# A change to a kernel

A Trainium2 kernel in Tile. Each change is traced through the code before it is run; then its result is given, and at the end why.

## The inputs

From the reference program:

~~~python
D_MODEL = 1024
BATCH = 1
SEQ = 512
DEPTH = 1
GRID_W = 64
EPS = 1e-6
NEG_INF = -1e30
NA_HEADS = 8
NA_HEAD_DIM = 64
NA_WIN_H = 8
NA_WIN_W = 16
NA_QBLOCK_W = 16
NA_BAND_W = NA_QBLOCK_W + NA_WIN_W
NA_WIDTH = NA_HEADS * NA_HEAD_DIM
MLA_HEADS = 8
MLA_QK_NOPE = 64
MLA_QK_ROPE = 32
MLA_V_DIM = 64
MLA_Q_LORA = 256
MLA_KV_LORA = 128
MLA_QBLOCK = 128
MLA_WIDTH = MLA_HEADS * MLA_V_DIM
ROPE_THETA = 10000.0
MIX_WIDTH = NA_WIDTH + MLA_WIDTH
D_IN = 3 * NA_WIDTH + MLA_Q_LORA + MLA_KV_LORA + MLA_QK_ROPE
D_FF = 2816
kernel_name = "hybrid_na_mla_macaron_block"
_drawn_inputs = setup_inputs
def setup_inputs(seed: int = 0) -> dict:
    key = jax.random.key(seed)
    ks = iter(jax.random.split(key, 32))
    def w(shape, fan_in):
        return jax.random.normal(next(ks), shape, jnp.float32) * (fan_in ** -0.5)
    def gain(n):
        return 1.0 + 0.05 * jax.random.normal(next(ks), (DEPTH, n), jnp.float32)
    L = DEPTH
    return {
        "x": jax.random.normal(next(ks), (BATCH, SEQ, D_MODEL), jnp.float32),
        "ffn1_pre_g": gain(D_MODEL),
        "ffn1_w_gu": w((L, D_MODEL, 2 * D_FF), D_MODEL),
        "ffn1_w_down": w((L, D_FF, D_MODEL), D_FF),
        "ffn1_post_g": gain(D_MODEL),
        "mix_pre_g": gain(D_MODEL),
        "w_in": w((L, D_MODEL, D_IN), D_MODEL),
        "na_rpb": 0.1 * jax.random.normal(next(ks), (L, NA_HEADS, 2 * NA_WIN_H - 1, 2 * NA_WIN_W - 1), jnp.float32),
        "mla_q_norm_g": gain(MLA_Q_LORA),
        "mla_w_uq": w((L, MLA_Q_LORA, MLA_HEADS * (MLA_QK_NOPE + MLA_QK_ROPE)), MLA_Q_LORA),
        "mla_kv_norm_g": gain(MLA_KV_LORA),
        "mla_w_ukv": w((L, MLA_KV_LORA, MLA_HEADS * (MLA_QK_NOPE + MLA_V_DIM)), MLA_KV_LORA),
        "na_out_norm_g": gain(NA_WIDTH),
        "mla_out_norm_g": gain(MLA_WIDTH),
        "w_out": w((L, MIX_WIDTH, D_MODEL), MIX_WIDTH),
        "mix_post_g": gain(D_MODEL),
        "ffn2_pre_g": gain(D_MODEL),
        "ffn2_w_gu": w((L, D_MODEL, 2 * D_FF), D_MODEL),
        "ffn2_w_down": w((L, D_FF, D_MODEL), D_FF),
        "ffn2_post_g": gain(D_MODEL),
    }
def setup_inputs(seed=0):
    import zlib
    import numpy as np
    out = dict(_drawn_inputs(seed))
    spreads = {}
    factors = {'ffn2_post_g': 3.595}
    for name, (base, spread) in spreads.items():
        noise = np.random.default_rng([zlib.crc32(name.encode()), seed]).standard_normal(out[name].shape)
        drawn = base * np.exp(spread * noise) if base else spread * noise
        out[name] = __import__('jax').numpy.asarray(drawn.astype(out[name].dtype))
    for name, factor in factors.items():
        out[name] = (out[name] * factor).astype(out[name].dtype)
    return out
~~~

## The kernel

This version passes the check below. Parts that the changes do not touch are left out, as marked.

~~~python
import math
from bisect import bisect_left, bisect_right
from contextlib import ExitStack
from heapq import heapify, heappop, heappush
import numpy as np
import concourse.bass as bass
import concourse.tile as tile
from concourse import mybir
from concourse._compat import with_exitstack
F32 = mybir.dt.float32
F32R = mybir.dt.float32r
AF = mybir.ActivationFunctionType
ALU = mybir.AluOpType
AX = mybir.AxisListType
P = 128
D = 1024
S = 512
NT = S // P
KD = D // P
FF = 2816
NFC = FF // P
GW = 64
GR = 8
EPS = 1e-6
NH = 8
TAIL = 3
class Ring:
    def __init__(self, items):
        self.items = items
        self.i = 0
    def get(self):
        r = self.items[self.i % len(self.items)]
        self.i += 1
        return r
class Plan:
    ahead, margin = 250, 0
    TAIL = {"ACT": 95, "DVE": 75, "POOL": 45, "PE": 176}
    LAG = {"ACT": 60, "DVE": 50, "POOL": 85, "PE": 120, "SP": 60}
    def __init__(self, tc):
        self.tc, self.ops, self.maps, self.lead = tc, [], {}, 0
        nc = tc.nc
        self.engines = {"ACT": nc.scalar, "DVE": nc.vector, "POOL": nc.gpsimd, "PE": nc.tensor, "SP": nc.sync}
    def engine(self, name):
        plan = self
        class Engine:
            def __getattr__(self, op):
                return lambda *a, **k: plan.add(name, op, a, k)
        return Engine()
    @staticmethod
    def runs(x):
        name, ap = x.tensor.name, [list(d) for d in x.ap]
        kind = name.rsplit("_", 1)[0]
        if kind in ("h1", "h2", "gd0", "gd1"):
            n = math.prod(c for _, c in ap)
            return [((kind, 0), [(x.offset, x.offset + n)])]
        if kind not in ("m32", "memr", "psum"):
            return []
        pitch, parts = ap[0]
        p0, o = divmod(x.offset, pitch)
        runs = [(o, o + 1)]
        for step, c in sorted(ap[1:], key=lambda d: abs(d[0])):
            if step == 0 or c == 1:
                continue
            lo, hi = runs[0][0], runs[-1][1]
            if abs(step) <= hi - lo:
                a, b = (0, step * (c - 1))[:: 1 if step > 0 else -1]
                runs = [(lo + a, hi + b)]
            else:
                runs = sorted((a + step * i, b + step * i) for i in range(c) for a, b in runs)
        if kind == "psum":
            return [((kind, 0), sorted({(a // 512 * 512, (b + 511) // 512 * 512) for a, b in runs}))]
        halves = [i for i in range(2) if p0 < 64 * i + 64 and p0 + parts > 64 * i]
        return [((kind, i), runs) for i in halves]
    def touch(self, n, key, lo, hi, write, deps):
        starts, pieces = self.maps.setdefault(key, ([0], [(None, ())]))
        for x in (lo, hi):
            i = bisect_right(starts, x) - 1
# ... lines 78 to 80 left out
        for i in range(bisect_left(starts, lo), bisect_left(starts, hi)):
            w, readers = pieces[i]
            if w is not None and w != n:
                deps.add(w)
            if write:
                deps.update(r for r in readers if r != n)
                pieces[i] = (n, ())
            elif not readers or readers[-1] != n:
                pieces[i] = (w, readers + (n,))
    def add(self, eng, op, a, k):
        is_ap = lambda x: hasattr(x, "ap") and hasattr(x, "offset")
        outs = [x for x in (*a[:1], k.get("out"), k.get("accum_out")) if x is not None and is_ap(x)]
        ins = [x for x in (*a[1:], *(v for n, v in k.items() if n not in ("out", "accum_out"))) if is_ap(x)]
        n, deps = len(self.ops), set()
        for x in ins:
# ... lines 96 to 102 left out
        cols = max(math.prod(c for _, c in list(x.ap)[1:]) for x in outs[:1] + ins)
        kind = lambda x: x.tensor.name.rsplit("_", 1)[0]
        size = math.prod(c for _, c in list(outs[0].ap))
        big = [x for x in ins if math.prod(c for _, c in list(x.ap)[1:]) > 1]
# ... lines 107 to 115 left out
        else:
# ... lines 117 to 121 left out
            fix += 90 * (AF.Exp in a) + 1280 * (cols == 1 and (AF.Exp in a or AF.Silu in a)) + 45 * (op == "scalar_tensor_tensor")
            if k.get("accum_out") is not None:
                fix += 195 if eng == "ACT" else 75
            busy = fix + per * cols - tail
            in_psum = sum(kind(x) == "psum" for x in big + outs)
            lock = in_sb > 1 or in_sb and (eng == "POOL" or not in_psum and eng == "DVE")
        self.ops.append((eng, op, a, k, deps, busy, tail, lock, dma, self.lead))
    def place(self, prio, back):
        ops, n = self.ops, len(self.ops)
        left, after = self.left[back][:], self.after[back]
# ... lines 132 to 137 left out
        for i in range(n):
            if not left[i]:
                heappush(soon[ops[i][0]], (0.0, prio[i], i))
        done = 0
        while done < n:
# ... lines 143 to 157 left out
            if lk:
                s = max(s, lock)
                lock = s + busy
            if e == "PE" and not back:
                if s > idle + 1900:
                    warm = s + 3400
# ... lines 164 to 183 left out
            else:
                end = s + busy + (0 if back else tail)
            start[i] = s if not back else -(end if xfer else s + busy)
            done += 1
            for j in after[i]:
                same = ops[j][0] == e and not xfer
                est[j] = max(est[j], s + busy if same else end + (self.LAG[e] + ops[j][6] if back else self.LAG[ops[j][0]]))
                left[j] -= 1
                if not left[j]:
                    heappush(soon[ops[j][0]], (est[j], prio[j], j))
            self.span = max(free.values())
        return start
    def issue(self, rounds=6):
        n = len(self.ops)
        f = [[] for _ in range(n)]
        b = [list(o[4]) for o in self.ops]
        for j, d in enumerate(b):
            for i in d:
                f[i].append(j)
        self.after = f, b
        self.left = [len(x) for x in b], [len(x) for x in f]
        prio, best = list(range(n)), None
        for r in range(rounds):
            start = self.place(prio, 0)
            if best is None or self.span < best[0]:
                best = self.span, start
            late = self.place([-s for s in start], 1)
            prio = [p - o[9] for p, o in zip(late, self.ops)]
        for i in sorted(range(n), key=lambda i: (best[1][i], i)):
            eng, op, a, k = self.ops[i][:4]
            r = getattr(self.engines[eng], op)(*a, **k)
            self.tc.keep_in_program_order(r)
def r_(ap):
    return ap.bitcast(F32R)
@with_exitstack
def hybrid_block(ctx, tc, A, out):
    nc = tc.nc
    plan = Plan(tc)
    ACT, DVE, POOL, PE, SP = (plan.engine(e) for e in ("ACT", "DVE", "POOL", "PE", "SP"))
    NCOL, N32 = 53184, 14144
    sb = ctx.enter_context(tc.tile_pool(name="sb", bufs=1))
    pp = ctx.enter_context(tc.tile_pool(name="pp", bufs=1, space=bass.MemoryType.PSUM))
    dp = ctx.enter_context(tc.tile_pool(name="dp", bufs=1, space=bass.MemoryType.DRAM))
    m32 = sb.tile([P, N32], F32, name="m32")
    mem = sb.tile([P, NCOL - N32], F32R, name="memr").bitcast(F32)
    at = [0, 0]
    psum = pp.tile([P, 8 * 512], F32, name="psum")
    h1 = dp.tile([S, D], F32, name="h1")
    h2 = dp.tile([S, D], F32, name="h2")
    gd = [dp.tile([NFC * P, S], F32, name=f"gd{i}") for i in range(2)]
    def bank(i, n=512):
        return psum[:, i * 512 : i * 512 + n]
    def new(n):
        at[0] += n
        assert at[0] <= N32
        return m32[:, at[0] - n : at[0]]
    def newr(n):
        at[1] += n
        assert at[1] <= NCOL - N32
        return mem[:, at[1] - n : at[1]]
    ident = new(P)
    tokt = new(NT * 64).rearrange("p (n c) -> p n c", n=NT)
    gout = new(8)
    ones = new(2)
    ors = [new(8) for _ in range(2)]
    nhalf = new(1)
    zero = new(1)
    stat = Ring([new(8) for _ in range(24)])
    raws = Ring([new(1024) for _ in range(3)])
    his = Ring([newr(1024) for _ in range(4)])
    los = Ring([newr(1024) for _ in range(4)])
    big = new(5248)
    gbuf, scr = big[:, :2048], big[:, 2048:]
    def cut(n, k, o=0):
        return Ring([scr[:, o + i * n : o + (i + 1) * n] for i in range(k)])
    tmps = cut(1024, 3)
    sqr = scr[:, 2688:3200]
    bst = Ring([new(8) for _ in range(8)])
    gbs = Ring([gbuf[:, :1024], gbuf[:, 1024:]])
    hall = new(4096)
    h = [hall[:, n * 1024 : (n + 1) * 1024] for n in range(NT)]
    tbl = h[3][:, 512:]
    mask = h[2][:, 512:768]
    tts = [new(1024)]
    R0 = at[1]
    def reg(o, n):
        assert R0 + o + n <= NCOL - N32
        return mem[:, R0 + o : R0 + o + n]
    xb = [0, 4096]
    def xt(k, t0, t1):
        out = []
        for a in range(2):
            o = a * 2048 + k * 256
            if t1 <= 256 or t0 >= 256:
                out.append(reg(xb[t0 // 256] + o + t0 % 256, t1 - t0))
            else:
                v = reg(xb[0] + o, 256)
                out.append(bass.AP(tensor=v.tensor, offset=v.offset, ap=[v.ap[0], [xb[1] - xb[0], 2], [1, 256]]))
        return out
    DVE.memset(nhalf, -0.5)
    DVE.memset(ones, 1.0)
    DVE.memset(zero, 0.0)
    def load_g(name, n=1024):
        t = gbs.get()
        v = A[name]
        SP.dma_start(t[:, :n], bass.AP(tensor=v.tensor, offset=v.offset, ap=[[0, P], [1, n]]))
        return t
    def split(dst_hi, dst_lo, src, eng=DVE):
        ACT.copy(r_(dst_hi), src)
        n = src.shape[-1]
        for c in [slice(i, i + 512) for i in range(0, n, 512)] if eng is POOL else [slice(0, n)]:
            eng.tensor_tensor(r_(dst_lo[..., c]), src[..., c], dst_hi[..., c], ALU.subtract)
    def fetch(src, n=1024):
        raw = raws.get()[:, :n]
        SP.dma_start(raw, src)
        return raw
    def load_w(src, n=1024, eng=DVE, raw=None, to=None):
        raw = fetch(src, n) if raw is None else raw
        hi, lo = to or (his.get()[:, :n], los.get()[:, :n])
        split(hi, lo, raw, eng)
        return hi, lo
    def mm(ps, a, b, start, stop):
        return PE.matmul(ps, r_(a), r_(b), start=start, stop=stop, skip_group_check=True)
    def mm3(ps, a, b, start, stop):
        mm(ps, a[0], b[0], start, False)
        mm(ps, a[0], b[1], False, False)
        mm(ps, a[1], b[0], False, stop)
    def rstd(ms, st=stat):
        r = st.get()[:, 0:1]
        POOL.tensor_tensor(r, ms, nhalf, ALU.pow)
        return r
    def row_rms(src, scratch, scale, eps, st=stat):
        s = st.get()
        ACT.activation(scratch, src, AF.Square, scale=scale, accum_out=s[:, 0:1])
        DVE.tensor_scalar(s[:, 1:2], s[:, 0:1], eps, None, ALU.add)
        return rstd(s[:, 1:2], st)
    def norm(n, g, t=None, sq=None, st=stat):
        t = tmps.get() if t is None else t
        r = row_rms(h[n], t if sq is None else sq, 1.0 / 32, EPS, st)
        DVE.scalar_tensor_tensor(t, h[n], r, g, ALU.mult, ALU.mult)
        return t
    def put_xT(n, t, banks, raw=None):
        for hf in range(2):
            b = bank(banks[hf])
# ... lines 328 to 336 left out
            ]
            split(d[0], d[1], bv)
            if raw is not None:
                ACT.copy(raw[:, hf * 512 : hf * 512 + 512], b)
    def ffn(w_gu, w_dn, gpost, on_tile, L, first, resid, mid_tile=None, rs=None):
        direct, steps = L["direct"], L["steps"]
        gdr = gd[0 if rs is not None else 1].rearrange("(c p) t -> c p t", p=P)
        ws = {}
        def load_gu(c):
            for u in range(2):
                i = 2 * c + u
                hi, lo = load_w(w_gu[i], **L["own"].get(i, {}))
                ws[c, u] = (hi.rearrange("p (k j) -> p k j", k=KD), lo.rearrange("p (k j) -> p k j", k=KD))
        def gate_up(cs, spans, nxt):
            pb = {(c, u): bank((4 + 2 * c + u) % 8) for c in cs for u in range(2)}
            for i, (t0, t1) in enumerate(spans):
                for c in cs:
                    order = [(k, u) for u in range(2) for k in range(KD)]
                    for k, u in sorted(order) if c in by_k else order:
                        wh, wl = ws[c, u]
                        mm3(pb[c, u][:, t0:t1], (wh[:, k, :], wl[:, k, :]), xt(k, t0, t1),
                            k == 0 and i == 0, k == KD - 1 and i == len(spans) - 1)
            nxt()
            for c in cs:
                tm = L["tmp"].get()
                sil, g = tm[:, :512], tm[:, 512:]
                if rs is None:
                    ACT.activation(sil, pb[c, 0], AF.Silu)
                else:
                    DVE.tensor_tensor(sil, pb[c, 0], rs, ALU.mult)
                    ACT.activation(sil, sil, AF.Silu)
                    DVE.tensor_tensor(sil, sil, rs, ALU.mult)
                DVE.tensor_tensor(g, pb[c, 1], sil, ALU.mult)
                SP.dma_start(gdr[c], g)
        sums, sets = L["sums"], L["sets"]
# ... lines 372 to 374 left out
        A_ = {}
        def operands(c):
            m = sets[0 if c == direct else (NFC - 1 - c) % 3]
            sm = sums[L["order"](c)]
            if not raw4:
                o = raws.i % 3
                raw4.append(Ring([raws.items[o], tts[0], raws.items[(o + 1) % 3], raws.items[(o + 2) % 3]]))
            S1, S2, S3, S4 = (sm[:, 512 * i : 512 * i + 512] for i in range(4))
            rg, ru = raw4[0].get(), raw4[0].get()
# ... lines 384 to 399 left out
        def winograd(c):
# ... lines 401 to 403 left out
            B = L["B"]
            def prod(ps, i, b):
                ah, al_ = A_[c][i]
                bh, bl = (v.rearrange("p (k t) -> p k t", k=4) for v in B[b])
                for k in range(4):
                    ks = slice(k * P, k * P + P)
                    mm3(ps, (ah[:, ks], al_[:, ks]), (bh[:, k, :], bl[:, k, :]), k == 0, k == 3)
# ... lines 411 to 420 left out
            G, U = gates.get(), ups.get()
# ... lines 422 to 435 left out
        def after(c):
            if 0 < c < direct - 1:
                load_gu(c + 1)
            for f in steps.get(c, ()):
                f()
            if c == direct - 1:
                operands(direct)
# ... lines 443 to 459 left out
        c0, n_pairs, n_first = L["pairs"]
# ... lines 461 to 468 left out
        def load_gT(c):
            raw = half_g.get()
            SP.dma_start(raw, gdr[c])
            m = slots[c]
            gT[c] = (m[:, :512], m[:, 512:])
            split(m[:, :512], m[:, 512:], raw)
        half_g = Ring([gbuf[:, 1024:1536], gbuf[:, 1536:], tts[0][:, :512], tts[0][:, 512:]])
        def down(c, n, w, first, last, hfs=(0, 1)):
            t = slice(n * P, (n + 1) * P)
            for (a, b) in ((0, 0), (0, 1), (1, 0)):
                for hf in hfs:
                    mm(bank(at[n, hf]), gT[c][a][:, t], w[b][:, hf * 512 : hf * 512 + 512],
                       first and a + b == 0, last and a == 1)
# ... lines 482 to 517 left out
        def down_pairs():
            gs = Ring(range(4))
            W = {i: weight_operands(i, c0 + 2 * i) for i in range(4)}
# ... lines 521 to 525 left out
            def products(n, pairs, fresh):
                for i in pairs:
                    G = gate_operands(gs.get(), c0 + 2 * i, n)
                    for b, l, r in terms[:: -1 if i == n_pairs - 1 else 1]:
                        mm3(bank(b), G[l], W[i][r], b > 3 and fresh and i == 0, i == n_pairs - 1)
                    if n == 2 and 4 + i < n_pairs:
                        W[4 + i] = weight_operands(4 + i, c0 + 8 + 2 * i)
            def join(to, spare, last, back):
                p1, u2, u3 = spare
                ACT.copy(p1, bank(4))
# ... lines 536 to 611 left out
    def wino_steps(x, B, like):
        at = {"11": (0, 0), "21": (1, 0), "22": (1, 1), "T1": (0, 0), "T2": (1, 1), "T3": (0, 1), "T4": (1, 0)}
        def put(name):
            return lambda: split(like(B[name][0]), like(B[name][1]), x(*at[name]))
        def less(eng, a, b, out):
            return lambda: eng.tensor_tensor(x(*out), x(*a), x(*b), ALU.subtract)
        sums = {
            "T1": less(DVE, (0, 1), (0, 0), (0, 0)), "T3": less(DVE, (1, 1), (0, 1), (0, 1)),
            "T2": less(DVE, (1, 1), (0, 0), (1, 1)), "T4": less(DVE, (1, 0), (1, 1), (1, 0)),
        }
        return put, sums
    def tok_rows(v, n):
        return bass.AP(tensor=v.tensor, offset=v.offset + n * 16 * D, ap=[[D, 16], [GW * D, GR], [1, D]])
    def load_bias(i):
        v = A["rpb"]
        for c in range(16):
            src = bass.AP(tensor=v.tensor, offset=v.offset + i * 15 * 256 + 8 + c, ap=[[256, GR], [64, 32], [1, 32]])
            SP.dma_start(tts[i][GR * c : GR * c + GR, :], src)
# ... lines 630 to 635 left out
        PE.matmul(bank(3, P), one, one, start=True, stop=True, skip_group_check=True)
# ... lines 637 to 640 left out
    def two(c, x, k0, k1):
        v, w = x[2 * c], x[2 * c + 1]
        return bass.AP(tensor=v.tensor, offset=v.offset + k0 * P,
                       ap=[v.ap[0], [w.offset - v.offset, 2], [1, (k1 - k0) * P]])
    def load_wx(c, k0, k1, eng=SP):
        eng.dma_start(two(c, wraw, k0, k1), A["ffn1_w_gu"][2 * c : 2 * c + 2].rearrange("u p c -> p u c")[:, :, k0 * P : k1 * P])
    def split_wx(c, k0, k1, eng=ACT):
        hi, lo, src = (two(c, x, k0, k1) for x in (his.items, los.items, wraw))
        if eng is ACT:
            ACT.copy(r_(hi), src)
        else:
            DVE.tensor_copy(r_(hi), src)
        DVE.tensor_tensor(r_(lo), src, hi, ALU.subtract)
    def load_xT(k0, k1):
        SP.dma_start(xall[:, k0:k1, :], A["xT"][k0:k1].rearrange("k p t -> p k t"))
    def split_xT(k):
        hi, lo = (
            bass.AP(tensor=v.tensor, offset=v.offset, ap=[v.ap[0], [xb[1] - xb[0], 2], [1, 256]])
            for v in (reg(xb[0] + a * 2048 + k * 256, 256) for a in range(2))
        )
        src = xraw[k].rearrange("p (a t) -> p a t", a=2)
        ACT.activation(r_(hi), src, AF.Copy, scale=gcol[:, k : k + 1])
        DVE.scalar_tensor_tensor(r_(lo), src, gcol[:, k : k + 1], hi, ALU.mult, ALU.subtract)
# ... lines 664 to 698 left out
    def all_rows(b, v, o):
        parts = reg(o, 512), reg(o + 512, 512)
        split(*parts, v)
        for i in range(2):
            mm(bank(b), oner, parts[i], i == 0, i == 1)
# ... lines 704 to 717 left out
    def load_wv():
        gm.append(load_g("mix_pre_g"))
        for u in range(4):
            o = 18432 + 2048 * u
            wv.append(load_w(A["w_v"][u], to=(reg(o, 1024), reg(o + 1024, 1024))))
    def mix_xT(n):
        put_xT(n, mixt[n], (2 * n, 2 * n + 1))
    def mid1(n):
        if n == 0:
            load_wv()
            load_bias(0)
        if n > 1:
            mix_xT(n - 2)
    def after1(n, t):
        mixt[n] = t
        SP.dma_start(h1[n * P : (n + 1) * P, :], h[n])
        mixt[n] = norm(n, gm[0], mixt[n], psum[:, 2 * n * 512 : (2 * n + 2) * 512])
    def pairs(spots):
        return {k: (reg(a, 1024), reg(b, 1024)) for k, (a, b) in spots.items()}
    his_los = mem[:, :7168]
    B1 = pairs({k: (8192 + 2048 * i, 9216 + 2048 * i) for i, k in enumerate(("11", "21", "22", "T1", "T2", "T3", "T4"))})
    def scale(k):
        return lambda: DVE.scalar_tensor_tensor(xraw[k], xraw[k], gcol[:, k : k + 1], rs, ALU.mult, ALU.mult)
    put, sums = wino_steps(lambda i, j: xall[:, 4 * i : 4 * i + 4, 256 * j : 256 * j + 256], B1,
# ... lines 742 to 757 left out
    def nb():
        return prb.get()
    V = reg(8192, 4096).rearrange("p (n c) -> p n c", n=NT)
    def put_v(V, n, ps):
        v = V[:, n, :]
        f = lambda o, s: bass.AP(tensor=v.tensor, offset=v.offset + o, ap=[v.ap[0], [256, 4], [s, 2], [1, 64]])
        split(f(0, 192), f(64, 64), ps.rearrange("p (j e d) -> p j e d", j=4, e=2))
# ... lines 765 to 767 left out
        ps = bank(2 * n)
# ... lines 769 to 777 left out
    def qk_pair(j):
        m = reg(15360 + 3200 * (j % 2), 3200)
        t4 = [m[:, 1152 + i * 512 : 1664 + i * 512] for i in range(4)]
        qk[j] = [(m[:, 0:576], t4[0], t4[1]), (m[:, 576:1152], t4[2], t4[3])]
        for u in range(2):
            wh, wl = (a.rearrange("p (k c) -> p k c", k=KD) for a in load_w(A["w_qk"][2 * j + u]))
            ps = bank(nb())
            for k in range(KD):
                mm3(ps, (wh[:, k, :], wl[:, k, :]), xt(k, 0, S), k == 0, k == KD - 1)
            for e in range(2):
                q, kh, kl = qk[j][e]
                src = ps[e * 64 : e * 64 + 64, :]
                a, b = e * 64, 64 - e * 64
                if u == 0:
                    ACT.activation(r_(q[a : a + 64, :S]), src, AF.Copy, scale=-0.125)
                    DVE.scalar_tensor_tensor(r_(q[b : b + 64, :S]), src, -0.125, q[a : a + 64, :S], ALU.mult, ALU.subtract)
                    DVE.tensor_copy(r_(q[:, S:]), q[:, 0:64])
                else:
                    ACT.copy(r_(kh[a : a + 64]), src)
                    DVE.tensor_tensor(r_(kl[a : a + 64]), src, kh[a : a + 64], ALU.subtract)
                    ACT.copy(r_(kh[b : b + 64]), src)
                    POOL.tensor_copy(r_(kl[b : b + 64]), kl[a : a + 64])
    oT = {}
    oA = reg(26624, 4096)
    Q_AT = (7168, 5120, 18432, 19456, 20480, 4096, 6144, 25600)
    W_AT = ((12288, 12800, 13312, 13824), (7168, 7680, 21504, 22016), (18432, 18944, 22528, 23040), (23552, 24064, 15872, 17920))
    sqs = [h[0][:, 512:], tts[0][:, :512]]
    def put_o(j, ps, c0=0):
        m = oA[:, j * 1024 : (j + 1) * 1024] if j < 4 else reg(Q_AT[2 * j - 7], 1024)
        oT[j] = (m[:, :512], m[:, 512:])
        g, w = j // 4, ps.shape[-1]
        hi, lo = m[:, c0 : c0 + w], m[:, 512 + c0 : 512 + c0 + w]
        ACT.activation(r_(hi), ps, AF.Copy, scale=gout[:, j : j + 1])
        DVE.scalar_tensor_tensor(r_(lo), ps, gout[:, j : j + 1], hi, ALU.mult, ALU.subtract)
        acc = sqs[g][:, c0 : c0 + w]
        def square(o):
            if g:
                POOL.tensor_tensor(o, ps, ps, ALU.mult)
            else:
                ACT.activation(o, ps, AF.Square)
        if j % 4 == 0:
            square(acc)
            return
        sq = sqr[:, c0 : c0 + w]
        square(sq)
        if j < 7:
            POOL.tensor_tensor(acc, acc, sq, ALU.add)
    def o_rstd(g, ns):
        b = bank(trb.get(), 8)
        w = 2 * len(ns)
        for i, v in enumerate((sqs[g], sqr)[: g + 1]):
            for n, t in enumerate(ns):
                PE.matmul(b[:, 2 * n : 2 * n + 2], v[:, t * P : (t + 1) * P], ones, start=i + n == 0,
                          stop=i == g, skip_group_check=True)
        s = stat.get()[:, :w]
        DVE.tensor_scalar(s, b[:, :w], 1.0 / 512, EPS, ALU.mult, ALU.add)
        r = ors[g][:, 2 * ns[0] : 2 * ns[0] + w]
        POOL.tensor_tensor(r, s, nhalf.to_broadcast([P, w]), ALU.pow)
        return ors[g][:, ::2]
    def by_column(l, k, o, outs):
        DVE.reciprocal(l[:, :k], l[:, :k])
        v = bass.AP(tensor=l.tensor, offset=l.offset, ap=[l.ap[0], [1, k], [0, 64]])
        POOL.tensor_copy(o.rearrange("p (k c) -> p k c", k=k), v)
        for n, out in enumerate(outs):
            PE.transpose(out, o[:, n * P : (n + 1) * P], ident)
    def na_bias(hd):
        tt = tts[hd // 4].rearrange("p (r j c) -> p r j c", r=GR, j=4)[:, :, hd % 4, :]
        tm = tmr.get()
        rev = tt[:, ::-1, ::-1].rearrange("p r c -> p c r")
        f = lambda x: x.rearrange("p (c r) -> p c r", r=GR)
        z = zero.to_broadcast([P, 16, GR])
        POOL.tensor_tensor(f(tm[:, :256]), f(mask), rev, ALU.subtract)
        for p, o in ((slice(0, 64), 0), (slice(64, P), 16)):
            POOL.tensor_tensor(f(tm[p, 256:]), z[p], rev[p, o : o + 16, :], ALU.subtract)
        return tm
    tmr = Ring([gbuf[:, 384 * i : 384 * i + 384] for i in range(3)])
    tms = {}
    def na_pair(j):
# ... lines 856 to 859 left out
        for e in range(2):
            hd = 2 * j + e
            for x in (hd, hd + 1):
                if x < NH and x not in tms:
                    tms[x] = na_bias(x)
            tm = tms[hd]
            q, kh, kl = heads[e]
            pt = pts.get()
            ph, pl = pt[:, :896], pt[:, 896:]
            for n in range(NT):
# ... lines 870 to 873 left out
                if n < 3:
                    for i, k in enumerate((kh, kl)):
                        mm(ps, qn, k[:, n * P : n * P + 256], i == 0, i == 1)
                    sc = half.get()
                    DVE.tensor_tensor_reduce(out=sc, in0=ps, in1=tm[:, :256], scale=1.0, scalar=3.0e38,
                                             op0=ALU.add, op1=ALU.min, accum_out=mn)
                else:
                    for i, k in enumerate((kh, kl)):
                        k = k.rearrange("p (m t) -> p m t", m=NT)[:, 0:NT:3, :]
                        mm(ps.rearrange("p (m t) -> p m t", m=2), qn, k, i == 0, i == 1)
                    sc = half.get()[:, :P]
                    for p, o in ((slice(0, 64), P), (slice(64, P), 0)):
                        DVE.tensor_tensor_reduce(out=sc[p], in0=ps[p, o : o + P], in1=tm[p, 256:], scale=1.0,
                                                 scalar=3.0e38, op0=ALU.add, op1=ALU.min, accum_out=mn[p])
                ACT.activation(sc, sc, AF.Exp, bias=mn, scale=-1.0, accum_out=l[:, 2 * n + e : 2 * n + e + 1])
                L = sc.shape[-1]
                bt = bank(trb.get(), L)
# ... lines 891 to 893 left out
                if n < 3:
                    split(ph[:, c : c + 256], pl[:, c : c + 256], bt)
                else:
                    f = lambda x: bass.AP(tensor=x.tensor, offset=x.offset + 832, ap=[x.ap[0], [-832, 2], [1, 64]])
                    split(f(ph), f(pl), bt.rearrange("p (m t) -> p m t", m=2))
            if e:
                o, r = gbuf[:, 1152:1664], bank(trb.get())
                v = r[:, 448:]
                v = bass.AP(tensor=v.tensor, offset=v.offset, ap=[v.ap[0], [-448, 2], [1, 64]])
                by_column(l, 8, o, [r[:, 64 + n * P : 192 + n * P] for n in range(3)] + [v])
                ACT.copy(o, r)
            for m in range(NT):
                c0, c1 = max(256 * m - 64, 0), min(256 * m + 192, 896)
                t0 = max(P * m - 64, 0)
                v = V[:, m, hd * P : (hd + 1) * P]
                for i, pr in enumerate((ph, pl)):
                    mm(po[e][:, t0 : t0 + c1 - c0], v, pr[:, c0:c1], m + i == 0, m == NT - 1 and i == 1)
            a, b = e * 64, 64 - e * 64
            ACT.copy(ov[a : a + 64], po[e][b : b + 64])
            DVE.tensor_tensor(ov[a : a + 64], po[e][a : a + 64], ov[a : a + 64], ALU.add)
        DVE.tensor_tensor(o, ov, o, ALU.mult)
        put_o(j, o)
    pts = Ring([reg(21760, 1792), reg(23552, 1792)])
    qk_pair(0)
    for hd in range(2):
        tms[hd] = na_bias(hd)
    load_bias(1)
    na_pair(0)
    qk_pair(1)
    na_pair(1)
    qk_pair(2)
    na_pair(2)
    qk_pair(3)
    SP.dma_start(tbl, A["tbl"])
    SP.dma_start(tokt.rearrange("p n c -> p (n c)"), A["tokt"])
    na_pair(3)
    rA = o_rstd(0, range(NT))
    gc = (gbuf[:, 1792:], h[2][:, 768:896])
    v = A["g_c"]
    for t, o in zip(gc, (0, 256)):
        SP.dma_start(t, bass.AP(tensor=v.tensor, offset=v.offset + o, ap=[[0, P], [1, t.shape[-1]]]))
    cb = [t[:, :512] for t in h]
    wc = [load_w(A["w_c"][u], 832) for u in range(4)]
    prep = Ring(list(range(6)))
    cT = reg(14336, 4096).rearrange("p (a b t) -> p a b t", a=2, b=4)
    cTh = [cT[:, 0, i, :] for i in range(4)]
    cTl = [cT[:, 1, i, :] for i in range(4)]
    def latent(n):
        ps = bank(nb(), 416)
        for k in range(KD):
            w = [a.rearrange("p (k c) -> p k c", k=2)[:, k % 2, :] for a in wc[k // 2]]
            mm3(ps, xt(k, n * P, (n + 1) * P), w, k == 0, k == KD - 1)
        s = stat.get()
        ACT.activation(cb[n][:, :256], ps[:, :256], AF.Square, scale=1.0 / 16, accum_out=s[:, 0:1])
        ACT.activation(cb[n][:, 256:384], ps[:, 256:384], AF.Square, scale=128.0 ** -0.5, accum_out=s[:, 1:2])
        DVE.tensor_scalar(s[:, 2:4], s[:, 0:2], EPS, None, ALU.add)
        r = stat.get()
        POOL.tensor_tensor(r[:, 0:2], s[:, 2:4], nhalf.to_broadcast([P, 2]), ALU.pow)
        r1, r2 = r[:, 0:1], r[:, 1:2]
        c = cb[n]
        DVE.scalar_tensor_tensor(c[:, 0:256], ps[:, 0:256], r1, gc[0], ALU.mult, ALU.mult)
        DVE.scalar_tensor_tensor(c[:, 256:384], ps[:, 256:384], r2, gc[1], ALU.mult, ALU.mult)
        tk = tokt[:, n, :]
        DVE.tensor_tensor(c[:, 384:416], ps[:, 384:416], tk[:, 0:32], ALU.mult)
        v = ps[:, 400:416]
        v = bass.AP(tensor=v.tensor, offset=v.offset, ap=[v.ap[0], [-16, 2], [1, 16]])
        DVE.tensor_tensor(c[:, 416:448].rearrange("p (a c) -> p a c", a=2), v,
                          tk[:, 32:64].rearrange("p (a c) -> p a c", a=2), ALU.mult)
        v = [bass.AP(tensor=x.tensor, offset=x.offset, ap=[x.ap[0], [0, 2], [1, 32]])
             for x in (c[:, 384:416], c[:, 416:448])]
        DVE.tensor_tensor(c[:, 448:512].rearrange("p (a c) -> p a c", a=2), v[0], v[1], ALU.add)
    def latent_T(n):
        b = bank(prep.get())
        for i in range(4):
            PE.transpose(b[:, i * P : (i + 1) * P], cb[n][:, i * P : (i + 1) * P], ident)
        t = slice(n * P, (n + 1) * P)
        split(cT[:, 0, :, t], cT[:, 1, :, t], b.rearrange("p (b t) -> p b t", b=4))
    for n in range(NT):
        latent(n)
    for n in range(NT):
        latent_T(n)
    raw = raws.get()
    for u in range(2):
        SP.dma_start(raw[:, 512 * u : 512 * u + 512].rearrange("p (h c) -> p h c", h=NH),
                          A["w_ukv"].rearrange("p (h u c) -> p h u c", u=2, h=NH)[:, :, u])
    w = load_w(None, raw=raw, to=(reg(12288, 1024), reg(13312, 1024)))
    wk, wv = ([x[:, o : o + 512] for x in w] for o in (0, 512))
    V2 = reg(0, 4096).rearrange("p (n c) -> p n c", n=NT)
    def latent_v(n):
        ps = bank(prep.get())
        t = slice(n * P, (n + 1) * P)
        mm3(ps, (cTh[2][:, t], cTl[2][:, t]), wv, True, True)
        put_v(V2, n, ps)
    for n in range(NT):
        latent_v(n)
    Q = {}
    wq = {}
    def q_weights(u):
        raw = raws.get()
        to, src = raw.rearrange("p (i c) -> p i c", i=8), A["w_uq"][u].rearrange("p (i c) -> p i c", i=8)
        for o, c0, c1 in ((0, 0, 96), (96, 80, 96), (112, 64, 80)):
            SP.dma_start(to[:, :, o : o + c1 - c0], src[:, :, c0:c1])
        wq[u] = [x.rearrange("p (k h c) -> p k h c", k=2, h=4) for x in load_w(None, raw=raw)]
    def q_head(hd):
        hi, lo = wq[hd // 4]
        i = hd % 4
        ps = bank(prep.get())
        for k in range(2):
            mm3(ps, (hi[:, k, i, :], lo[:, k, i, :]), (cTh[k], cTl[k]), k == 0, k == 1)
        q = reg(Q_AT[hd], 1024)
        Q[hd] = (q[:, :512], q[:, 512:])
        DVE.tensor_tensor(ps, ps, tbl, ALU.mult)
        split(q[:, :512], q[:, 512:], ps)
    q_weights(0)
    q_weights(1)
    for hd in range(NH):
        q_head(hd)
    kbuf = [(cTh[3], cTl[3])]
    for o in range(4):
        m = reg(21504 + 1024 * o, 1024)
        kbuf.append((m[:, :512], m[:, 512:]))
    kbuf += [(cTh[i], cTl[i]) for i in (0, 1, 2)]
    def rope_rows(hd):
        k = cT[64:128, :, 3, :]
        d = kbuf[hd][0][64:128, :]
        step = kbuf[hd][1].offset - kbuf[hd][0].offset
        o = r_(bass.AP(tensor=d.tensor, offset=d.offset, ap=[d.ap[0], [step, 2], [1, 512]]))
        POOL.dma_start(o, r_(k))
    def k_pair(j):
        ps = bank(prep.get())
        w = [a[:, j * P : (j + 1) * P] for a in wk]
        mm3(ps, w, (cTh[2], cTl[2]), True, True)
        for e in range(2):
            hd = 2 * j + e
            kh, kl = kbuf[hd]
            split(kh[0:64], kl[0:64], ps[e * 64 : e * 64 + 64, :])
    def mla_pair(j, hf):
        po = bank(pob.get())
        c0 = hf * 256
        o = osr.get()
        l = stat.get()
        for e in range(2):
            hd = 2 * j + e
            kt = kbuf[hd]
            qh, ql = Q[hd]
            pt = pts.get()
            ph, pl = (pt[:, a * 1024 : (a + 1) * 1024].rearrange("p (m t) -> p m t", m=NT) for a in range(2))
            for n in (2 * hf, 2 * hf + 1):
                t = slice(n * P, (n + 1) * P)
                ps = bank(scb.get())
                mm3(ps, (qh[:, t], ql[:, t]), kt, True, True)
                s = stat.get()
                DVE.tensor_reduce(s[:, 0:1], ps, AX.X, ALU.min)
                sc = half.get()
                i = 2 * (n % 2) + e
                ACT.activation(sc, ps, AF.Exp, bias=s[:, 0:1], scale=-1.0, accum_out=l[:, i : i + 1])
                bt = bank(trb.get())
                for m in range(NT):
                    PE.transpose(bt[:, m * P : (m + 1) * P], sc[:, m * P : (m + 1) * P], ident)
                t = slice(n % 2 * P, (n % 2 + 1) * P)
                split(ph[:, :, t], pl[:, :, t], bt.rearrange("p (m t) -> p m t", m=NT))
            pe = po[:, e * 256 : (e + 1) * 256]
            for m in range(NT):
                v = V2[:, m, hd * P : (hd + 1) * P]
                mm(pe, v, ph[:, m, :], e == 0 and m == 0, False)
                mm(pe, v, pl[:, m, :], False, m == NT - 1)
            a, b = e * 64, 64 - e * 64
            ACT.copy(o[a : a + 64], pe[b : b + 64])
            DVE.tensor_tensor(o[a : a + 64], pe[a : a + 64], o[a : a + 64], ALU.add)
        r = rowb.get()
        by_column(l, 4, tts[0][:, 512:768], [r[:, :P], r[:, P:]])
        DVE.tensor_tensor(o, r, o, ALU.mult)
        put_o(4 + j, o, c0)
    scb, trb, pob, prb = Ring((0, 1)), Ring((2, 3)), Ring((4,)), Ring((5, 6))
    rowb = Ring([bank(7)[:, :256], bank(7)[:, 256:]])
    pts = Ring([reg(8192, 2048), reg(10240, 2048)])
    half, osr = cut(512, 4), cut(256, 2, 2048)
    def w_out_a(n, hf):
        t, c = slice(n * P, (n + 1) * P), slice(hf * 512, hf * 512 + 512)
        ps = bank(nb())
        for j in range(4):
            oh, ol = oT[j]
            mm3(ps, (oh[:, t], ol[:, t]), (wa[j][0][:, c], wa[j][1][:, c]), j == 0, j == 3)
        ACT.activation(h[n][:, c], ps, AF.Copy, scale=rA[:, n : n + 1])
    def w_b(j):
        to = [reg(o, 512) for o in W_AT[j]]
        step = [b - a for a, b in zip(W_AT[j][::2], W_AT[j][1::2])]
        raw = fetch(A["w_out"][4 + j]).rearrange("p (a c) -> p a c", a=2)
        hi, lo = (bass.AP(tensor=x.tensor, offset=x.offset, ap=[x.ap[0], [d, 2], [1, 512]])
                  for x, d in zip(to[::2], step))
        split(hi, lo, raw, POOL)
        return to[:2], to[2:]
    def w_out_b(n, b0, hr, mg=None):
        t = slice(n * P, (n + 1) * P)
        mx = h[n]
        SP.dma_start(hr, h1[n * P : (n + 1) * P, :])
        ps = psum[:, b0 * 512 : b0 * 512 + 1024]
        for j in range(4):
            oh, ol = oT[4 + j]
            for hf in range(2):
                c = slice(hf * 512, hf * 512 + 512)
                mm3(ps[:, c], (oh[:, t], ol[:, t]), (wb[j][0][hf], wb[j][1][hf]), j == 0, j == 3)
        DVE.scalar_tensor_tensor(mx, ps, rB[:, n : n + 1], mx, ALU.mult, ALU.add)
        mg = mx if mg is None else mg
        if mg is not mx:
            DVE.tensor_tensor(mg, mx, gp, ALU.mult)
        sq = reg(14336, 1)
        sq = r_(bass.AP(tensor=sq.tensor, offset=sq.offset, ap=[sq.ap[0], [2048, 2], [1, 512]]))
        r = row_rms(mx.rearrange("p (a c) -> p a c", a=2), sq, 1.0 / 32, EPS, bst)
        if mg is mx:
            DVE.tensor_tensor(mg, mx, gp, ALU.mult)
        DVE.scalar_tensor_tensor(mx, mg, r, hr, ALU.mult, ALU.add)
        SP.dma_start(h2[n * P : (n + 1) * P, :], mx)
        r = row_rms(mx.rearrange("p (a c) -> p a c", a=2), sq, 1.0 / 32, EPS, bst)
        DVE.scalar_tensor_tensor(hr, mx, r, gn, ALU.mult, ALU.mult)
        put_xT(n, hr, (2, 3), mx)
    for hd in range(1, NH - 1):
        rope_rows(hd)
    for j in range(4):
        k_pair(j)
    rope_rows(NH - 1)
    wa = [load_w(A["w_out"][j], eng=POOL) for j in range(4)]
    gp, gn = load_g("mix_post_g"), load_g("ffn2_pre_g")
    wb = [w_b(0)]
    parts = [(n, hf) for n in (2, 3, 0, 1) for hf in range(2)]
    for i, (j, hf) in enumerate(((0, 1), (0, 0), (1, 1), (1, 0), (2, 1), (3, 1))):
        mla_pair(j, hf)
        for _ in range((2, 1, 1, 1, 2, 1)[i]):
            w_out_a(*parts.pop(0))
        if i == 1:
            wb.append(w_b(1))
        if i == 3:
            wb += [w_b(2), w_b(3)]
    rB = o_rstd(1, (2, 3))
    xb[1] = 26624
    mla_pair(2, 0)
    w_out_b(2, 5, raws.get())
    mla_pair(3, 0)
    w_out_b(3, 5, raws.get())
    ACT.activation(scr[:, 0:1], half.items[3][:, 0:1], AF.Silu)
    o_rstd(1, (0, 1))
    w_out_b(0, 5, tmps.get(), tmps.items[2])
    w_out_b(1, 0, tmps.get(), tmps.items[2])
    def after2(n, t):
        for hf in range(2):
            c = slice(hf * 512, hf * 512 + 512)
            SP.dma_start(tok_rows(out, n)[:, :, c], h[n][:, c])
    B2 = pairs({"11": (xb[0], xb[0] + 2048), "21": (xb[0] + 1024, xb[0] + 3072), "22": (xb[1] + 1024, xb[1] + 3072)}
               | {k: (4096 + 2048 * i, 5120 + 2048 * i) for i, k in enumerate(("T1", "T2", "T3", "T4"))})
    h4 = hall.rearrange("p (n k t) -> p n k t", n=NT, k=KD)
    put, sums = wino_steps(lambda i, j: h4[:, 2 * j : 2 * j + 2, 4 * i : 4 * i + 4, :], B2,
                           lambda v: v.rearrange("p (k n t) -> p n k t", k=4, n=2))
    steps2 = {1: [sums["T1"], sums["T3"], sums["T2"], put("T1"), sums["T4"]], 2: [put("T2"), put("T3"), put("T4")]}
    L2 = {
        "tmp": cut(1024, 3), "sums": (hall[:, :2048], gbuf),
        "sets": (reg(12288, 7168), reg(19456, 7168), his_los), "B": B2, "steps": steps2, "direct": 3,
        "own": {4: {"to": (reg(20480, 1024), reg(24576, 1024)), "eng": POOL}},
        "order": lambda c: c % 2,
        "pairs": (3, 8, 4), "w_at": (19456, 0, 7168, -8192),
        "g_at": ((14336, 15360), (16384, 17408), (26624, 27648), (28672, 29696)),
        "slots": (18432, 25600, 0, 1024), "w_last": 19456,
    }
    ffn(A["ffn2_w_gu"], A["ffn2_w_down"], "ffn2_post_g", after2, L2, (256, 0), lambda n: h2[n * P : (n + 1) * P, :])
    plan.issue()
def _tables():
    c = np.arange(S) // GR
    r = np.arange(S) % GR
    inv = (1.0 / (np.float32(10000.0) ** (np.arange(8, dtype=np.float32) / np.float32(8)))).astype(np.float32)
    ang = np.concatenate([r[:, None].astype(np.float32) * inv, c[:, None].astype(np.float32) * inv], -1)
    cos = np.cos(ang.astype(np.float64))
    sin = np.sin(ang.astype(np.float64))
    scale = -(96.0 ** -0.5)
    tbl = np.empty((P, S), np.float64)
    tbl[:64] = scale
    tbl[64:80] = tbl[80:96] = scale * cos.T
    tbl[96:112] = -scale * sin.T
    tbl[112:128] = scale * sin.T
    tok = np.concatenate([cos, cos, -sin, sin], -1).reshape(NT, P, 64).transpose(1, 0, 2)
    ci = np.arange(P) // GR
    kc = np.arange(32)
    bad = (kc[None] < ci[:, None]) | (kc[None] >= ci[:, None] + 16)
    m = np.repeat(np.where(bad, 1e30, 0.0), GR, axis=1)
    f = lambda a: np.ascontiguousarray(a, dtype=np.float32)
    return {"ident": f(np.eye(P)), "tbl": f(tbl), "tokt": f(tok.reshape(P, NT * 64)), "mask": f(m)}
def _layout(inputs):
    a = {k: np.asarray(v) for k, v in inputs.items()}
    x = a["x"].reshape(GR, GW, KD, P)
    d = {"x": a["x"].reshape(S, D), "xT": x.transpose(2, 3, 1, 0).reshape(KD, P, S)}
# ... lines 1182 to 1192 left out
    d["w_c"] = w[:, :, 1536:].reshape(4, 2, P, 416).transpose(0, 2, 1, 3).reshape(4, P, 832)
    rp = np.zeros((NH, 15, 64), np.float32)
    rp[:, :, 16:47] = a["na_rpb"][0][:, ::-1, ::-1]
    d["rpb"] = rp.reshape(2, 4, 15, 64).transpose(0, 2, 1, 3)
    d["g_c"] = np.concatenate([a["mla_q_norm_g"], a["mla_kv_norm_g"]], -1).reshape(1, 384)
    d["w_uq"] = a["mla_w_uq"].reshape(2, P, 2, 384).transpose(2, 1, 0, 3).reshape(2, P, 768)
    d["w_ukv"] = a["mla_w_ukv"].reshape(P, 1024)
    d["g_o"] = np.concatenate([a["na_out_norm_g"], a["mla_out_norm_g"]], -1).reshape(8, P).T
    d["w_out"] = a["w_out"].reshape(8, P, 1024)
    d.update(_tables())
    return {k: np.ascontiguousarray(v) for k, v in d.items()}
def kernel(**inputs):
    import concourse.bacc as bacc
# ... lines 1206 to 1208 left out
    for name, a in _layout(inputs).items():
        arrays["in_" + name] = a
        aps[name] = nc.dram_tensor("in_" + name, a.shape, mybir.dt.from_np(a.dtype), kind="ExternalInput").ap()
    out = nc.dram_tensor("out_0", (S, D), F32, kind="ExternalOutput").ap()
# ... lines 1213 to 1217 left out
~~~

## The check

Each version is built for the chip and then run in the instruction-level simulator with its race detector on. The run must end, and the outputs must be finite and agree with the reference within bounds. A version can fail by a data race, a semaphore race, a deadlock, NaN or inf, wrong values, a read of memory that it has not written, or a refusal by the build. The simulator fills memory that was never written with NaN and refuses most reads of bytes that still belong to an earlier tile. Tile gives a tile its slot at its first write; tiles of one tag take their slots in the order in which the code first writes them, while other ready work may be reordered; a deadlock over slots is found when the kernel is built.

## Change 1, to the kernel above

~~~diff
--- before.py
+++ after.py
@@ -24,6 +24,7 @@
 EPS = 1e-6
 NH = 8
 TAIL = 3
+Q_SCALE = -(96.0 ** -0.5)
 class Ring:
     def __init__(self, items):
         self.items = items
@@ -262,7 +263,7 @@
     gbs = Ring([gbuf[:, :1024], gbuf[:, 1024:]])
     hall = new(4096)
     h = [hall[:, n * 1024 : (n + 1) * 1024] for n in range(NT)]
-    tbl = h[3][:, 512:]
+    cos4, sin4 = h[3][:, 512:], h[1][:, 512:]
     mask = h[2][:, 512:768]
     tts = [new(1024)]
     R0 = at[1]
@@ -924,9 +925,13 @@
     qk_pair(2)
     na_pair(2)
     qk_pair(3)
-    SP.dma_start(tbl, A["tbl"])
+    v = A["tbl"]
+    SP.dma_start(cos4, bass.AP(tensor=v.tensor, offset=v.offset + 64 * S, ap=[[0, 4], [S, 32], [1, S]]))
     SP.dma_start(tokt.rearrange("p n c -> p (n c)"), A["tokt"])
     na_pair(3)
+    for i in range(4):
+        SP.dma_start(sin4[32 * i : 32 * i + 32],
+                     bass.AP(tensor=v.tensor, offset=v.offset + 112 * S, ap=[[-16 * S, 2], [S, 16], [1, S]]))
     rA = o_rstd(0, range(NT))
     gc = (gbuf[:, 1792:], h[2][:, 768:896])
     v = A["g_c"]
@@ -959,9 +964,10 @@
         v = bass.AP(tensor=v.tensor, offset=v.offset, ap=[v.ap[0], [-16, 2], [1, 16]])
         DVE.tensor_tensor(c[:, 416:448].rearrange("p (a c) -> p a c", a=2), v,
                           tk[:, 32:64].rearrange("p (a c) -> p a c", a=2), ALU.mult)
-        v = [bass.AP(tensor=x.tensor, offset=x.offset, ap=[x.ap[0], [0, 2], [1, 32]])
-             for x in (c[:, 384:416], c[:, 416:448])]
-        DVE.tensor_tensor(c[:, 448:512].rearrange("p (a c) -> p a c", a=2), v[0], v[1], ALU.add)
+        DVE.tensor_tensor(c[:, 448:480], c[:, 384:416], c[:, 416:448], ALU.add)
+        v = c[:, 496:512]
+        v = bass.AP(tensor=v.tensor, offset=v.offset, ap=[v.ap[0], [-16, 2], [1, 16]])
+        DVE.tensor_copy(v, c[:, 448:480].rearrange("p (a c) -> p a c", a=2))
     def latent_T(n):
         b = bank(prep.get())
         for i in range(4):
@@ -990,24 +996,39 @@
     wq = {}
     def q_weights(u):
         raw = raws.get()
-        to, src = raw.rearrange("p (i c) -> p i c", i=8), A["w_uq"][u].rearrange("p (i c) -> p i c", i=8)
-        for o, c0, c1 in ((0, 0, 96), (96, 80, 96), (112, 64, 80)):
-            SP.dma_start(to[:, :, o : o + c1 - c0], src[:, :, c0:c1])
-        wq[u] = [x.rearrange("p (k h c) -> p k h c", k=2, h=4) for x in load_w(None, raw=raw)]
-    def q_head(hd):
-        hi, lo = wq[hd // 4]
-        i = hd % 4
-        ps = bank(prep.get())
-        for k in range(2):
-            mm3(ps, (hi[:, k, i, :], lo[:, k, i, :]), (cTh[k], cTl[k]), k == 0, k == 1)
-        q = reg(Q_AT[hd], 1024)
-        Q[hd] = (q[:, :512], q[:, 512:])
-        DVE.tensor_tensor(ps, ps, tbl, ALU.mult)
-        split(q[:, :512], q[:, 512:], ps)
+        src = A["w_uq"][u].rearrange("p (i c) -> p i c", i=8)
+        for o, c0, c1 in ((0, 0, 64), (512, 64, 96)):
+            SP.dma_start(raw[:, o : o + 8 * (c1 - c0)].rearrange("p (i c) -> p i c", i=8), src[:, :, c0:c1])
+        wq[u] = load_w(None, 768, raw=raw[:, :768])
+    def q_heads(u):
+        for i in range(4):
+            q = reg(Q_AT[4 * u + i], 1024)
+            Q[4 * u + i] = (q[:, :512], q[:, 512:])
+        def product(o, step):
+            ps = bank(prep.get())
+            for k in range(2):
+                mm3(ps, [x[:, o + step * k : o + step * k + P] for x in wq[u]], (cTh[k], cTl[k]), k == 0, k == 1)
+            return ps
+        ps, p2 = product(512, P), bank(prep.get())
+        DVE.tensor_tensor(p2, ps, sin4, ALU.mult)
+        DVE.tensor_tensor(ps, ps, cos4, ALU.mult)
+        for a, x in enumerate((ps, p2)):
+            m = reg(8192 + 2048 * u + 1024 * a, 1024)
+            split(m[:, :512], m[:, 512:], x)
+            for i in range(4):
+                q = reg(Q_AT[4 * u + i], 1024)
+                SP.dma_start(r_(q[64 + 32 * a : 96 + 32 * a]), r_(m[32 * i : 32 * i + 32]))
+        for j in range(2):
+            ps = product(P * j, 256)
+            for e in range(2):
+                hi, lo = (x[0:64] for x in Q[4 * u + 2 * j + e])
+                x = ps[64 * e : 64 * e + 64]
+                ACT.activation(r_(hi), x, AF.Copy, scale=Q_SCALE)
+                DVE.scalar_tensor_tensor(r_(lo), x, Q_SCALE, hi, ALU.mult, ALU.subtract)
     q_weights(0)
     q_weights(1)
-    for hd in range(NH):
-        q_head(hd)
+    for u in range(2):
+        q_heads(u)
     kbuf = [(cTh[3], cTl[3])]
     for o in range(4):
         m = reg(21504 + 1024 * o, 1024)
~~~

### Trace

1. The diff, in order.
 - `Q_SCALE = -(96.0 ** -0.5)`: a new module constant.
 - `tbl` becomes `cos4` (h[3] columns 512 to 1023), and `sin4` is new in h[1] columns 512 to 1023.
 - Table loads: one SP DMA fills `cos4` from rows 64 on; four SP DMAs fill `sin4` after `na_pair(3)`.
 - `latent`: columns 448:480 take the sum, and 480:512 take a half-swapped copy.
 - `q_weights`: raw is packed as 8x64 then 8x32, 768 columns, with `load_w(None, 768, raw=raw[:, :768])`.
 - `q_head` becomes `q_heads(u)`: four `prep` banks per call, staging in reg(8192..12287), eight SBUF to SBUF DMAs on SP into `Q_AT` places, and nope rows scaled by ACT and DVE.

2. Table contents. `_tables` sets rows 64:80 and 80:96 to scale·cos, 96:112 to -scale·sin, and 112:128 to scale·sin. `ap=[[0, 4], [S, 32], [1, S]]` at 64·S repeats rows 64..95 four times, which is 128 rows of 512. The destination is [128, 512]; the counts agree at 65,536. `sin4` block i reads from 112·S with `[-16 * S, 2]`: rows 112..127, then 96..111. The lowest row is 96 and the highest 127, inside the table's 128. Each 32-row block is therefore [scale·sin, -scale·sin].

3. Do the signs still give the rotation? A rope product for one head has rows [x1, x2]. `p2` = [x1·scale·sin, -x2·scale·sin] lands in Q rows 96:112 and 112:128. The rotated query needs x1·sin in its second half and -x2·sin in its first, so K rows 96:112 must hold k2' and 112:128 must hold k1'. In `latent`, `v = c[:, 496:512]` with `[-16, 2]` writes sum[0:16] to 496:512 and sum[16:32] to 480:496. After the transpose of block 3, row 96 holds column 480 (k2') and row 112 holds column 496 (k1'). The pairing is right.

4. Are columns 448:512 all written before `latent_T` reads them? The sum writes 448:480. The copy writes 480:496 and 496:512 from 448:480, with no overlap between input and output. Both are DVE instructions, and the copy reads what the sum wrote; `touch` is partly left out, but `runs` gives both accesses an m32 range, and Tile adds semaphores by its own tracking. Closed.

5. Packed weights. `_layout` gives w_uq[u] as p by (k, 4 heads, 96), so i = 4k + h. Nope columns sit at 64i and rope columns at 512 + 32i. `product(512, P)` takes 512 + 128k, 128 wide, which is four heads of 32. `product(P * j, 256)` takes 128j + 256k, which is heads 2j and 2j+1. For u = 1, j = 1, k = 1 the start is 384 and the end 512. The last rope slice ends at 768, the width loaded. The two DMAs write 0:512 and 512:768, so `split` reads only written bytes.

6. PSUM. Earlier there were eight `prep.get()` calls over the heads. Now each `q_heads` takes one for rope, one for `p2` and two for nope, eight in total, so later bank rotation is unchanged. `DVE.tensor_tensor(p2, ps, sin4, ALU.mult)` has one PSUM input and an fp32 PSUM output, which is legal by the Trainium skill's PSUM page (at most one PSUM tensor input). `p2` is written in full before `split` reads it. `ps` is read into `p2` before its in-place product with `cos4`, in program order.

7. Is h[1][:, 512:] owned by someone else? Printed users of the upper halves include `sqs[0]` (h[0]), `mask` and `gc[1]` (h[2]) and `cos4` (h[3]). `cb` takes columns 0:512 only. `w_out_a` writes h[1] columns 512 on, but after `q_heads` in the trace. The owner of `ov` in `na_pair` is left out; the load of `sin4` is traced after `na_pair(3)`, so such a use would be ordered by tracked access. No printed line conflicts.

8. Staging. reg(8192 + 2048u + 1024a) gives 8192, 9216, 10240 and 11264, each 1024 wide, ending at 12288. `V` occupied 8192..12287 and its last reads are in `na_pair(3)`. `wk` begins at 12288. Attention's later `pts` reuse the same columns, after the staging DMAs in the trace. Q_AT[0] = 7168 ends at 8192 and does not touch the staging. Q_AT entries over the old xT (4096, 5120, 6144, 7168) follow `latent`. Closed.

9. Nope rows. `ps[64 * e : 64 * e + 64]` goes to Q rows 0:64 by ACT with `Q_SCALE`, and DVE forms ps·Q_SCALE - hi with one PSUM and one SBUF tensor. Start partitions are 0 or 64. The value matches the old table rows 0:64. Rows 64:96 and 96:128 come from the DMAs, so all 128 rows have a writer.

10. Are those DMAs legal on their issuer? The line is `SP.dma_start(r_(q[64 + 32 * a : 96 + 32 * a]), r_(m[32 * i : 32 * i + 32]))`. `r_` is `ap.bitcast(F32R)`, so the destination is float32r, and `SP` is `nc.sync`. The Trainium skill's page on DMA bandwidth and descriptors says that a float32r source is read as float32, so a float32r destination always counts as a cast; that casting DMAs belong to the GpSimd queue only; and that this restriction is enforced at build time. Equal dtypes on both sides therefore do not help.

11. Does any other SP transfer of the kernel have a float32r destination? `fetch`, `load_g`, the table loads and `q_weights` all write plain F32 views with no `r_`. The one similar transfer, in `rope_rows`, is `POOL.dma_start(o, r_(k))`, issued from GpSimd with the same bitcast. The new one takes the other queue. `Engine.__getattr__` only records the call; `plan.issue()` replays it as `nc.sync.dma_start`, where the refusal arises. All sixteen of these DMAs are unconditional.

12. Weighing. The arithmetic of the rotation, the packed slices, the banks and the staging space all hold up on the printed lines. The negative outer step on the DRAM source in `sin4` is unusual; its addresses stay in bounds, and the Trainium skill does not say that it is barred. The float32r destination on the sync queue is met on every schedule and before any simulation. The forecast is that the build refuses the kernel at the Q row placement DMAs.

Verdict before the run: the build refuses it (chance of passing: 5 in 100).

### Result

The version was refused by the build.

~~~text
ValueError: only gpsimd can initiate dmas that cast (dtypes that differ, or float32r to float32r), but attempted to cast in_=AP(tensor=Tile(name='memr_64', shape=VecI64([128, 39040]), dtype=dt.float32r, base_partition=0, manual_sbuf_range=None, manual_base_name=None, donated_from=None), offset=16384, ap=[[39040, 32], [1, 1024]], const_val=None, runtime_checks=(), dep_tracking_offset=None) to out=AP(tensor=Tile(name='memr_64', shape=VecI64([128, 39040]), dtype=dt.float32r, base_partition=0, manual_sbuf_range=None, manual_base_name=None, donated_from=None), offset=2513920, ap=[[39040, 32], [1, 1024]], const_val=None, runtime_checks=(), dep_tracking_offset=None)
  line 1235, in kernel: hybrid_block(tc, aps, out)
  line 1178, in hybrid_block: plan.issue()
  line 215, in issue: r = getattr(self.engines[eng], op)(*a, **k)
~~~

## Trying a fix

Step 10 found it. `offset=16384` is the staging at R0 = 8192 plus 8192; `offset=2513920` is partition 64 times 39040 plus 15360, thus `Q_AT[0]` = 7168. The first float32r copy sits on SP; the one placement line needs the GpSimd queue, as in `rope_rows`.

~~~diff
--- before.py
+++ after.py
@@ -1018,5 +1018,5 @@
             for i in range(4):
                 q = reg(Q_AT[4 * u + i], 1024)
-                SP.dma_start(r_(q[64 + 32 * a : 96 + 32 * a]), r_(m[32 * i : 32 * i + 32]))
+                POOL.dma_start(r_(q[64 + 32 * a : 96 + 32 * a]), r_(m[32 * i : 32 * i + 32]))
         for j in range(2):
             ps = product(P * j, 256)
~~~

All sixteen placements now leave from GpSimd, which may cast, and `r_` stays on both sides as in `rope_rows`. The copied halves are already float32r values, so nothing changes numerically. Banks and space totals stay. Sixteen more transfers join the Pool queue, and the plan reorders work around them. The `sin4` loads with their negative outer step precede the refused copy by data flow, so the builder took them, but they have not yet been simulated. A pass is likely. Chance of passing: 81 in 100.

The patched version was refused by the build.

~~~text
ValueError: I-4141: neuron-cc cannot compile the DMA traced at kernel.py:215. Its source access pattern on in_tbl is [[-8192, 2], [512, 16], [1, 512]] ([step, count] in elements, after Bass reshaped it to match the other side), starting at element 57344. Dim 0 has a step of -8192, and only a later dim may step backwards through DRAM. Issue one DMA for each step of dim 0, or copy in forward order and reorder afterwards (a matmul with a flipped identity reverses the partitions of finite values).
  line 1236, in kernel: r = run_bass_kernel_spmd(nc, [arrays], core_ids=[0])
~~~

### A second try, on top of the first

The first fault is gone: no cast is refused now, and a second one that it hid shows, at the compile of the finished kernel. The message names the source on `in_tbl` with steps -8192, 512 and 1, starting at element 57344. That is 112 times 512, so these are the `sin4` loads: `ap=[[-16 * S, 2], [S, 16], [1, S]]` has -16 * 512 = -8192 in dim 0, and only a later dim may step backwards through DRAM. Line 215 is merely the replay in `issue`. A repair must still place table rows 112 to 127 before rows 96 to 111 in each 32-row block. One forward DMA for each step of dim 0 does so, eight in all. No other printed DMA source steps backwards; the other negative steps stand in compute operands.

~~~diff
--- before.py
+++ after.py
@@ -930,7 +930,7 @@
     SP.dma_start(tokt.rearrange("p n c -> p (n c)"), A["tokt"])
     na_pair(3)
-    for i in range(4):
-        SP.dma_start(sin4[32 * i : 32 * i + 32],
-                     bass.AP(tensor=v.tensor, offset=v.offset + 112 * S, ap=[[-16 * S, 2], [S, 16], [1, S]]))
+    for i in range(8):
+        SP.dma_start(sin4[16 * i : 16 * i + 16],
+                     bass.AP(tensor=v.tensor, offset=v.offset + (112 - 16 * (i % 2)) * S, ap=[[S, 16], [1, S]]))
     rA = o_rstd(0, range(NT))
     gc = (gbuf[:, 1792:], h[2][:, 768:896])
~~~

Even `i` reads rows 112 to 127 and odd `i` rows 96 to 111, into sixteen partitions each, so eight loads cover all 128 partitions with the same values. Both sides count 16 by 512, and no step is negative. Space and banks are unchanged. `load_bias` already starts DMAs at multiples of eight partitions. What remains is that the simulator has not yet run the new rotation and the sixteen Pool copies; the traced arithmetic supports them, so a pass is likely. Chance of passing: 85 in 100.

The patched version passed the check.

The last run confirms both repairs together: SP's cast refusal had already gone in the first try's run, and the eight forward loads give correct values in the simulator. The patch cures the fault; the patched version was not run on a chip. It gives up four two-part loads for eight, and puts sixteen copies on the queue of POOL's own work. The first try's "so the builder took them" is false: the build refused those loads.

## Why change 1 failed

Two rules of the build decide the case. By the first message and the Trainium skill's page on DMA, a float32r to float32r transfer counts as a cast, which GpSimd alone may start. By the second message, dim 0 of a DMA source in DRAM may not step backwards; a later dim may. Before the change Q's rows needed no DMA, since `split` wrote them from PSUM, and `tbl` was loaded by one DMA over the whole table in forward order.

On a chip. The build refuses this version, so no program exists and nothing reaches a chip.

The trace in hindsight. The forecast was right. Steps 10 and 11 decided it. The count of sixteen holds: 2 calls, 2 values of `a`, 4 heads. Step 7 rests partly on the left-out owner of `ov`, and step 4 partly on the left-out lines of `touch`. The patched version's pass bears out, in the simulator, the packed weight slices, the staging columns and the Q row placement, which it keeps. The negative outer step, whose addresses steps 2 and 12 checked, was a second ground for refusal: in bounds, yet in dim 0. The refusal on the sync queue came first and hid it.

To carry over. When a change adds a DMA on a sync or scalar queue, check the dtype of each side after every bitcast: dtypes that differ count as a cast, and so does float32r to float32r, and a cast is accepted only from GpSimd. Check the sign of each step too: dim 0 of a DRAM source may not step backwards, even where every address is in bounds.
